# A change to a kernel

A Trainium2 kernel in raw Bass. Each change is traced through the code before it is run; then its result is given, and at the end why.

## The inputs

From the reference program:

~~~python
D_MODEL = 1024
BATCH = 1
SEQ = 256
DEPTH = 1
MOBA_HEADS = 8
MOBA_HEAD_DIM = 128
MOBA_WIDTH = MOBA_HEADS * MOBA_HEAD_DIM
MOBA_BLOCK = 256
MOBA_TOPK = 3
MOBA_QUERY_CHUNK = 64
DN_HEADS = 8
DN_KEY_DIM = 128
DN_VALUE_DIM = 128
DN_QK = DN_HEADS * DN_KEY_DIM
DN_V = DN_HEADS * DN_VALUE_DIM
DN_CONV = 4
DN_CHUNK = 64
IN_SIZES = (MOBA_WIDTH, MOBA_WIDTH, MOBA_WIDTH, DN_QK, DN_QK, DN_V, DN_V, DN_HEADS, DN_HEADS, D_MODEL, D_MODEL)
IN_WIDTH = sum(IN_SIZES)
N_EXPERTS = 64
N_GROUPS = 8
TOPK_GROUPS = 4
TOP_K = 8
EXPERT_DIM = 256
SHARED_DIM = 256
ROUTED_SCALE = 2.5
DISPATCH_BLOCK = 128
LN_EPS = 1e-5
RMS_EPS = 1e-6
L2_EPS = 1e-6
DEEPNORM_ALPHA = (2 * DEPTH) ** 0.25
DEEPNORM_BETA = (8 * DEPTH) ** -0.25
kernel_name = "moba_gdn_gated_merge_moe_deepnorm"
_drawn_inputs = setup_inputs
def setup_inputs(seed: int = 0) -> dict:
    key = jax.random.key(seed)
    ks = jax.random.split(key, 24)
    def nrm(k, shape, scale):
        return jax.random.normal(k, shape, jnp.float32) * scale
    dt = jnp.exp(jax.random.uniform(ks[4], (DEPTH, DN_HEADS), jnp.float32, math.log(1e-3), math.log(1e-1)))
    return {
        "x": nrm(ks[0], (BATCH, SEQ, D_MODEL), 1.0),
        "w_in": nrm(ks[1], (DEPTH, D_MODEL, IN_WIDTH), D_MODEL ** -0.5),
        "dn_conv_w": nrm(ks[2], (DEPTH, DN_CONV, 2 * DN_QK + DN_V), DN_CONV ** -0.5),
        "dn_a_log": jnp.log(jax.random.uniform(ks[3], (DEPTH, DN_HEADS), jnp.float32, 1.0, 16.0)),
        "dn_dt_bias": jnp.log(jnp.expm1(dt)),
        "dn_norm_w": 1.0 + nrm(ks[5], (DEPTH, DN_VALUE_DIM), 0.02),
        "w_branch_a": nrm(ks[6], (DEPTH, MOBA_WIDTH, D_MODEL), MOBA_WIDTH ** -0.5),
        "w_branch_b": nrm(ks[7], (DEPTH, DN_V, D_MODEL), DN_V ** -0.5),
        "w_out": nrm(ks[8], (DEPTH, D_MODEL, D_MODEL), D_MODEL ** -0.5 * DEEPNORM_BETA),
        "ln1_g": 1.0 + nrm(ks[9], (DEPTH, D_MODEL), 0.02),
        "ln1_b": nrm(ks[10], (DEPTH, D_MODEL), 0.02),
        "w_router": nrm(ks[11], (DEPTH, D_MODEL, N_EXPERTS), D_MODEL ** -0.5),
        "router_bias": nrm(ks[12], (DEPTH, N_EXPERTS), 0.01),
        "w_gate_e": nrm(ks[13], (DEPTH, N_EXPERTS, D_MODEL, EXPERT_DIM), D_MODEL ** -0.5),
        "w_up_e": nrm(ks[14], (DEPTH, N_EXPERTS, D_MODEL, EXPERT_DIM), D_MODEL ** -0.5),
        "w_down_e": nrm(ks[15], (DEPTH, N_EXPERTS, EXPERT_DIM, D_MODEL), EXPERT_DIM ** -0.5 * DEEPNORM_BETA),
        "w_gate_s": nrm(ks[16], (DEPTH, D_MODEL, SHARED_DIM), D_MODEL ** -0.5),
        "w_up_s": nrm(ks[17], (DEPTH, D_MODEL, SHARED_DIM), D_MODEL ** -0.5),
        "w_down_s": nrm(ks[18], (DEPTH, SHARED_DIM, D_MODEL), SHARED_DIM ** -0.5 * DEEPNORM_BETA),
        "ln2_g": 1.0 + nrm(ks[19], (DEPTH, D_MODEL), 0.02),
        "ln2_b": nrm(ks[20], (DEPTH, D_MODEL), 0.02),
    }
def setup_inputs(seed=0):
    import zlib
    import numpy as np
    out = dict(_drawn_inputs(seed))
    spreads = {}
    factors = {'dn_norm_w': 2.895, 'ln2_g': 2.837, 'ln2_b': 2.949}
    for name, (base, spread) in spreads.items():
        noise = np.random.default_rng([zlib.crc32(name.encode()), seed]).standard_normal(out[name].shape)
        drawn = base * np.exp(spread * noise) if base else spread * noise
        out[name] = __import__('jax').numpy.asarray(drawn.astype(out[name].dtype))
    for name, factor in factors.items():
        out[name] = (out[name] * factor).astype(out[name].dtype)
    return out
~~~

## The kernel

This version passes the check below. Parts that the changes do not touch are left out, as marked.

~~~python
from contextlib import ExitStack
import numpy as np
import concourse.bass as bass
from concourse import mybir
F32 = mybir.dt.float32
F32R = mybir.dt.float32r
I32 = mybir.dt.int32
BF16 = mybir.dt.bfloat16
ALU = mybir.AluOpType
ACT = mybir.ActivationFunctionType
AX = mybir.AxisListType
P = 128
D = 1024
T = 256
TT = T // P
KC = D // P
H = 8
DH = 128
NE = 64
FE = 256
# ... lines 21 to 29 left out
QK_SCALE = DH ** -0.5
# ... lines 31 to 68 left out
        self.count, self.trip = 0, None
    def did(self, instruction):
        instruction.then_inc(self.semaphore, 1)
        self.count += 1
    def settle(self):
        value = self.count
        if self.trip is not None:
            value = self.trip[0] * self.trip[1] + self.count
        self.engine.wait_ge(self.semaphore, value)
    def then(self, instruction):
        self.did(instruction)
        self.settle()
    def enter(self, i, per):
        self.trip, self.start = (i, per), self.count
    def leave(self, trips):
        per = self.trip[1]
        assert self.count - self.start == per, (self.count - self.start, per)
        self.count, self.trip = self.start + trips * per, None
# ... lines 87 to 92 left out
def build(nc, ctx, x, w_in, dn_conv_w, dn_a_log, dn_dt_bias, dn_norm_w, w_branch_a, w_branch_b, w_out, ln1_g, ln1_b,
          w_router, router_bias, w_gate_e, w_up_e, w_down_e, w_gate_s, w_up_s, w_down_s, ln2_g, ln2_b, table, out):
    def sem(name):
        return ctx.enter_context(nc.semaphore(name))
    place = {}
    def at(name, shape, offset, dtype=F32):
        t = nc.alloc_sbuf_tensor_at(name, shape, dtype, offset=offset)
        place[name] = offset + -(-int(np.prod(shape[1:])) * (2 if dtype == BF16 else 4) // 32) * 32
        return t
    SLOT = 2048
    RING = 16512
    MIXW = RING + 12 * SLOT * 4
# ... lines 105 to 116 stand in the diff
    vb = at("vb", [P, TT, H, DH], place["kd0"])
# ... lines 118 to 124 stand in the diff
    v_nat = at("v_nat", [P, TT, DH], place["qkT"])
    score = at("score", [P, 3, P], place["v_nat"])
# ... lines 127 to 136 stand in the diff
    normw = at("normw", [P, 1], place["alog"])
# ... lines 138 to 146 left out
    smx = at("smx", [P, 8], place["nbeg"])
    eps_l2 = at("eps_l2", [P, 1], place["smx"])
    eps_rms = at("eps_rms", [P, 1], place["eps_l2"])
# ... lines 150 to 156 stand in the diff
    assert END <= nc.sbuf_usable_end, (END, nc.sbuf_usable_end)
    L = at("L", [P, TT, H, P], RING + 6 * SLOT * 4)
# ... lines 159 to 173 left out
    def c(name, n=None):
        a = const[:, CONST[name][0]:CONST[name][1]]
        return a if n is None else a.rearrange("p (n c) -> p n c", n=n)
    ident = c("ident")
    bank = [ctx.enter_context(nc.psum_tensor(f"bank{i}", [P, 512], F32)) for i in range(8)]
# ... lines 179 to 185 stand in the diff
    proj_done = sem("proj_done")
    conv_step, act_done = sem("conv_step"), sem("act_done")
    v_turned, vb_done = sem("v_turned"), sem("vb_done")
    sq_done, sumsq_done, norm_act, norm_set = sem("sq_done"), sem("sumsq_done"), sem("norm_act"), sem("norm_set")
    pair_done, pair_set, kd_set = sem("pair_done"), sem("pair_set"), sem("kd_set")
    masked, lm_turned = sem("masked"), sem("lm_turned")
# ... lines 192 to 199 stand in the diff
    rout_in, shared_in, ln2_in = sem("rout_in"), [sem("gate_s_in"), sem("up_s_in"), sem("down_s_in")], sem("ln2_in")
    exp_in = [sem(f"exp_in{n}") for n in range(12)]
    x1_turned, x1T_vec, x1T_act = sem("x1_turned"), sem("x1T_vec"), sem("x1T_act")
    x1hi_set, x1lo_set = sem("x1hi_set"), sem("x1lo_set")
    log_done, logT_set, log_turned, sco_set = sem("log_done"), sem("logT_set"), sem("log_turned"), sem("sco_set")
# ... lines 205 to 213 left out
    wa_v = w_branch_a[0].rearrange("(k p) n -> p k n", p=P)
    wb_v = w_branch_b[0].rearrange("(k p) n -> p k n", p=P)
    wo_v = w_out[0].rearrange("(k p) n -> p k n", p=P)
    PAIRS, BATCH = NE // 2, 4
    x1r = at("x1r", [P, TT, 2, KC, P], place["const"], F32R)
    yr = at("yr", [P, 2, D], place["x1r"], F32R)
# ... lines 220 to 225 stand in the diff
    xg = [xg0, xg1]
    pick = at("pick", [P, TT, BATCH * SLOTS], TEMP, F32R)
# ... lines 228 to 236 left out
    w_gu_s = at("w_gu_s", [P, 2, KC, FE], MIXW)
# ... lines 238 to 251 left out
    wsum = at("wsum", [P, TT], place["top"])
# ... lines 253 to 267 stand in the diff
    PASSES = T // SLOTS
    block = ctx.enter_context(nc.Block())
    @block.sync
    def _(sp):
# ... lines 272 to 274 left out
        sp.dma_start(conv_rows[:], dn_conv_w[0].rearrange("j (c p) -> (j c) p", p=P)).then_inc(early_in, 16)
        sp.dma_start(dtb[:], dn_dt_bias[0:1, :].to_broadcast([P, H])).then_inc(vec_in, 16)
# ... lines 277 to 327 stand in the diff
        with sp.If(sp.value_load(most_i[0:1, 0:1], min_val=0, max_val=T) > SLOTS):
            with sp.Fori(1, PASSES) as q:
# ... lines 330 to 332 left out
        sp.dma_start(out[0].rearrange("(t p) d -> p t d", p=P), x_nat[:]).then_inc(out_sent, 16)
        sp.wait_ge(out_sent, 16)
    @block.tensor
    def _(pe):
# ... lines 337 to 343 stand in the diff
        pe.wait_ge(x_in, 16)
        pe.wait_ge(early_in, 48)
        for b in range(4):
            for n in range(4):
                k, t = 2 * b + n // 2, n % 2
# ... lines 349 to 356 stand in the diff
        pe.wait_ge(ab_set, 1)
# ... lines 358 to 361 left out
        pe.wait_ge(gate_vec, GATE_G)
# ... lines 363 to 385 stand in the diff
                for n in range(3):
# ... lines 387 to 463 left out
        for n in range(4):
            pe.wait_ge(rms_act, n + 1)
# ... lines 466 to 517 stand in the diff
            last.then_inc(x1_turned, 1)
# ... lines 519 to 637 left out
    def _(act):
        A = nc.scalar.activation
        act.sem_inc(act_done, 4)
        act.sem_inc(vb_done, 2)
# ... lines 642 to 654 stand in the diff
        s.then(A(g_e[:, :, 0:H], g_abs[:], ACT.Exp, scale=-1.0))
        act.wait_ge(const_set, 6)
# ... lines 657 to 662 stand in the diff
        for n in range(TT * H):
            act.wait_ge(wide_done, n // 4 + 1)
            A(edist[:, n], bank[n // 4][:, (n % 4) * P:(n % 4 + 1) * P], ACT.Abs,
              bias=ngc[:, n:n + 1]).then_inc(dist_done, 1)
# ... lines 667 to 669 left out
        A(edist[:], edist[:], ACT.Exp, scale=-1.0).then_inc(dist_done, 1)
        nc.scalar.preload_act_table_set("silu_and_others")
        act.wait_ge(gate_vec, GATE_ALL)
        with act.Fori(0, H // 2) as i:
# ... lines 674 to 686 stand in the diff
                    A(vb[:, t, bass.ds(h, 1)].rearrange("p a c -> p (a c)"), bank[6][:, t * P:(t + 1) * P], ACT.Copy,
                      scale=beta[:, t, bass.ds(h, 1)]).then_inc(vb_done, 1)
        nc.scalar.preload_act_table_set("natural_log_exp_and_others")
        act.wait_ge(act_done, 4 + 4 * H)
        with act.Fori(0, H // 2) as i:
# ... lines 692 to 700 left out
            for b in range(2):
                h = i * 2 + b
                act.wait_ge(pair_done, h + 3)
                A(kd0[:, bass.ds(h, 1)].rearrange("p a c -> p (a c)"), bank[4 + b][:, 0:P], ACT.Copy,
                  scale=e_last[:, bass.ds(h, 1)]).then_inc(kd_set, 1)
# ... lines 706 to 727 left out
        def pair(t, n):
            return t[:, 2 * n:2 * n + 2].rearrange("p h t -> p (h t)")
        for n in range(4):
            A(pair(osq, n), pair(oT, n), ACT.Square).then_inc(rms_act, 1)
        for n in range(4):
            act.wait_ge(rms_mm, n + 1)
            A(pair(osq, n), bank[4 + n][:], ACT.Ln, scale=1.0 / DH, bias=eps_rms[:]).then_inc(rms_act, 1)
# ... lines 735 to 769 stand in the diff
            A(moment[:, t, 1:2], moment[:, t, 1:2], ACT.Ln, bias=eps_ln[:]).then_inc(ln_act, 1)
            act.wait_ge(ln_act, 2 * t + 1)
            A(moment[:, t, 1:2], moment[:, t, 1:2], ACT.Exp, scale=-0.5).then_inc(ln_act, 1)
# ... lines 773 to 790 left out
        def expert_pass(q):
# ... lines 792 to 794 left out
            with act.Fori(0, NE // 8) as i:
                for m in range(4):
# ... lines 797 to 808 left out
                    for s in range(2):
                        A(yr[:, 0, s * 512:(s + 1) * 512], bank[1 + s][:], ACT.Copy,
                          scale=wslot[:, b:b + 1]).then_inc(yhi_set, 1)
# ... lines 812 to 816 left out
        for t in range(TT):
            act.wait_ge(ln2_vec, 8 * t + 5)
# ... lines 819 to 839 stand in the diff
        v.tensor_copy(conv_w[:], bank[4][:, 0:96]).then_inc(xT_vec, 1)
        dve.wait_ge(ab_done, 1)
        v.tensor_copy(abT[:], bank[5][0:16, 0:T]).then_inc(ab_set, 1)
# ... lines 843 to 851 left out
        s.then(v.scalar_tensor_tensor(decay_g[:], g_u[:], -1.0, alog[:].unsqueeze(1).to_broadcast(per_head),
                                      ALU.mult, ALU.mult))
        assert s.count == GATE_G
# ... lines 855 to 860 stand in the diff
# ... lines 861 to 863 left out
        assert s.count == GATE_CUM
# ... lines 865 to 870 stand in the diff
                                     c("tri").unsqueeze(1).to_broadcast(wide), ALU.mult, ALU.mult))
# ... lines 872 to 878 stand in the diff
            s.enter(i, 24)
            for b in range(2):
                h = i * 2 + b
                for n, first in enumerate((8, 0, 16)):
                    def tap(j):
                        return conv_w[:, bass.ds(h + (j * 24 + first), 1)]
                    dve.wait_ge(proj_done, h * 4 + (n + 1))
                    dve.wait_ge(act_done, h * 4 + (n + 1))
                    s.then(v.tensor_scalar(acc[:, n], bank[n][:, 0:T], tap(3), None, ALU.mult))
                    for d in range(1, 4):
# ... lines 889 to 894 stand in the diff
# ... lines 895 to 956 left out
        def pair(t, n):
            return t[:, 2 * n:2 * n + 2].rearrange("p h t -> p (h t)")
        for n in range(4):
            dve.wait_ge(rms_act, 9 + n)
            v.tensor_tensor(pair(oT, n), pair(oT, n), pair(osq, n), ALU.mult).then_inc(rms_vec, 1)
        for n in range(4):
# ... lines 963 to 1006 stand in the diff
# ... lines 1007 to 1014 left out
                s.then(v.tensor_scalar(x_nat[:, t], x_nat[:, t], moment[:, t, 0:1], moment[:, t, 1:2],
                                       ALU.subtract, ALU.mult))
# ... lines 1017 to 1023 stand in the diff
# ... lines 1024 to 1145 left out
~~~

## The check

Each version is built for the chip and then run in the instruction-level simulator with its race detector on. The run must end, and the outputs must be finite and agree with the reference within bounds. A version can fail by a data race, a semaphore race, a deadlock, NaN or inf, wrong values, a read of memory that it has not written, or a refusal by the build. The simulator fills memory that was never written with NaN and refuses most reads of bytes that still belong to an earlier tile.

## Change 1, to the kernel above

~~~diff
--- before.py
+++ after.py
@@ -105,12 +105,16 @@
     REST = MIXW + 32768
     ring = at("ring", [P, 12, SLOT], RING)
     mixw = at("mixw", [P, 2, 4, KC, P], MIXW)
+    xhi = at("xhi", [P, KC, T], RING, F32R)
+    xlo = at("xlo", [P, KC, T], place["xhi"], F32R)
+    whi = at("whi", [P, 4, KC, P], place["xlo"], F32R)
+    wlo = at("wlo", [P, 4, KC, P], place["whi"], F32R)
     x_nat = at("x_nat", [P, TT, D], REST)
     xT = at("xT", [P, KC, T], place["x_nat"])
     const = at("const", [P, NCONST], place["xT"])
     sga = at("sga", [P, KC, T], place["const"])
-    yaT = at("yaT", [P, H, T], place["sga"])
-    szT = at("szT", [P, H, T], place["yaT"])
+    yahi = at("yahi", [P, H, T], place["sga"], F32R)
+    szT = at("szT", [P, H, T], place["yahi"])
     kT1 = at("kT1", [P, H, P], place["szT"])
     qd1 = at("qd1", [P, H, P], place["kT1"])
     kd0 = at("kd0", [P, H, P], place["qd1"])
@@ -118,7 +122,7 @@
     TEMP = place["vb"]
     acc = at("acc", [P, 3, T], TEMP)
     v_act = at("v_act", [P, T], place["acc"])
-    conv_rows = at("conv_rows", [96, P], RING)
+    conv_rows = at("conv_rows", [96, P], place["szT"])
     w_ab = at("w_ab", [P, KC, 16], place["conv_rows"])
     kn = at("kn", [P, 2, 2 * T], TEMP)
     qkT = at("qkT", [P, 2, T], TEMP)
@@ -127,10 +131,17 @@
     prob = at("prob", [P, 3, P], place["score"])
     probT = at("probT", [P, 3, P], place["prob"])
     gtmp = at("gtmp", [P, 2, T], place["probT"])
-    merged = at("merged", [P, 2, T], place["v_nat"])
+    vT = at("vT", [P, T], place["probT"] + T * 4)
+    merged = at("merged", [P, T], TEMP)
+    mhi = at("mhi", [P, 2, T], place["merged"], F32R)
+    mlo = at("mlo", [P, 2, T], place["mhi"], F32R)
+    assert place["mlo"] <= place["probT"]
     SMALL = max(place["v_act"], place["gtmp"])
     conv_w = at("conv_w", [P, 96], SMALL)
     abT = at("abT", [16, T], place["w_ab"])
+    szhi = at("szhi", [P, H, T], place["x_nat"], F32R)
+    szlo = at("szlo", [P, H, T], place["kd0"], F32R)
+    yalo = at("yalo", [P, H, T], RING + 11 * SLOT * 4, F32R)
     ab = at("ab", [P, TT, 16], place["conv_w"])
     dtb = at("dtb", [P, H], place["ab"])
     alog = at("alog", [P, H], place["dtb"])
@@ -150,7 +161,6 @@
     one = at("one", [P, 1], place["eps_rms"])
     eps_ln = at("eps_ln", [P, 1], place["one"])
     ones = at("ones", [P, P], place["eps_ln"])
-    zeros = at("zeros", [P, 512], place["kd0"], BF16)
     stats = at("stats", [P, TT, 2, 6], place["ones"])
     moment = at("moment", [P, TT, 2], place["stats"])
     END = place["moment"]
@@ -179,7 +189,8 @@
     x_in, early_in, vec_in, ln1_in = sem("x_in"), sem("early_in"), sem("vec_in"), sem("ln1_in")
     mix_in = [[sem(f"mix_in{b}{k}") for k in range(4)] for b in range(2)]
     const_set = sem("const_set")
-    x_turned, xT_vec, xT_act = sem("x_turned"), sem("xT_vec"), sem("xT_act")
+    x_turned, xT_vec, xhi_set, xlo_set = sem("x_turned"), sem("xT_vec"), sem("xhi_set"), sem("xlo_set")
+    whi_set, wlo_set = sem("whi_set"), [sem("wlo_even_set"), sem("wlo_odd_set")]
     ab_done, ab_set = sem("ab_done"), sem("ab_set")
     gate_vec, gate_act = sem("gate_vec"), sem("gate_act")
     cum_done, wide_done, dist_done = sem("cum_done"), sem("wide_done"), sem("dist_done")
@@ -192,8 +203,12 @@
     inv_mm, inv_act, inv_vec = sem("inv_mm"), sem("inv_act"), sem("inv_vec")
     scan_mm, scan_act, scan_vec = sem("scan_mm"), sem("scan_act"), sem("scan_vec")
     rms_act, rms_vec, rms_mm = sem("rms_act"), sem("rms_vec"), sem("rms_mm")
-    att_act, att_mm, att_vec = sem("att_act"), sem("att_mm"), sem("att_vec")
-    mer_act, mer_vec = sem("mer_act"), sem("mer_vec")
+    score_done, att_vec = sem("score_done"), sem("att_vec")
+    vT_turned, p_turned, pv_done = sem("vT_turned"), sem("p_turned"), sem("pv_done")
+    qk_set, vT_set, exp_set, ga_set = sem("qk_set"), sem("vT_set"), sem("exp_set"), sem("ga_set")
+    v_set, probT_set, yahi_set, yalo_set = sem("v_set"), sem("probT_set"), sem("yahi_set"), sem("yalo_set")
+    szhi_set, szlo_set = sem("szhi_set"), sem("szlo_set")
+    gb_set, mer_vec, mhi_set, mlo_set = sem("gb_set"), sem("mer_vec"), sem("mhi_set"), sem("mlo_set")
     ln_act, ln_vec = sem("ln_act"), sem("ln_vec")
     out_sent = sem("out_sent")
     load_turn = sem("load_turn")
@@ -220,6 +235,7 @@
     xg0 = at("xg0", [P, 2, KC, P], place["szT"])
     w_rout = at("w_rout", [P, KC, NE], place["qd1"])
     r_bias = at("r_bias", [P, NE], place["w_rout"])
+    zeros = at("zeros", [P, 512], place["r_bias"], BF16)
     pos = at("pos", [P, TT, NE + 2 * BATCH], place["r_bias"])
     wgt = at("wgt", [P, TT, NE + 2 * BATCH], place["pos"])
     xg1 = at("xg1", [P, 2, KC, P], place["kd0"])
@@ -253,15 +269,19 @@
     most = at("most", [P, 1], place["wsum"])
     most_i = at("most_i", [P, 1], SMALL, I32)
     ln1v = at("ln1v", [P, 2, D], place["szT"])
-    def tiles_of(phase, h):
+    def tile_of(phase, h, k):
         def w(name):
             return w_in_v[:, :, bass.ds(COL[name] + h * P, P)]
         if phase == 0:
-            return [w("kb"), w("qb"), w("vb"), w("z")]
+            return w(("kb", "qb", "vb", "z")[k])
         if phase == 1:
-            return [w("qa"), w("ka"), w("va"), w("ga")]
-        return [w("gb"), wb_v[:, :, bass.ds(h * P, P)], wa_v[:, :, bass.ds(h * P, P)],
-                wo_v[:, bass.ds(h, 1), :].rearrange("p a (k c) -> p (a k) c", k=KC)]
+            return w(("qa", "ka", "va", "ga")[k])
+        if k == 0:
+            return w("gb")
+        if k == 1:
+            before = 0 if isinstance(h, int) and h == 0 else h - 1
+            return wo_v[:, bass.ds(before, 1), :].rearrange("p a (k c) -> p (a k) c", k=KC)
+        return (wb_v if k == 2 else wa_v)[:, :, bass.ds(h * P, P)]
     GATE_G, GATE_WIDE, GATE_CUM, GATE_ALL = 5, 6, 11, 14
     DIST_BANKS, SCAN_MM, LN_VEC = 18, 12, 16
     ROUT_SEL, ROUT_MOST = 32, 37
@@ -277,51 +297,58 @@
         sp.dma_start(alog[:], dn_a_log[0:1, :].to_broadcast([P, H])).then_inc(vec_in, 16)
         sp.dma_start(normw[:], dn_norm_w[0].rearrange("(p a) -> p a", a=1)).then_inc(vec_in, 16)
         def load(phase, i, b):
-            for k, src in enumerate(tiles_of(phase, i * 2 + b)):
-                sp.dma_start(mixw[:, b, k], src).then_inc(mix_in[b][k], 16)
+            for k in range(4):
+                sp.dma_start(mixw[:, b, k], tile_of(phase, i * 2 + b, k)).then_inc(mix_in[b][k], 16)
+        def load_freed(phase, i, b):
+            for w in wlo_set:
+                sp.wait_ge(w, i * 4 + (16 * phase + 2 * b - 2))
+            sp.sem_inc(load_turn, 1)
+            load(phase, i, b)
         for b in range(2):
             load(0, 0, b)
-        def load_weights(names, pair, b):
-            for n in names:
-                w = (w_gate_e, w_up_e, w_down_e)[n]
-                for a in range(2):
-                    src = w[0, bass.ds(pair * 2 + a, 1)].rearrange("a (p k) n -> p (a k n)", p=P)
-                    sp.dma_start(ring[:, 6 * b + 3 * a + n], src).then_inc(exp_in[6 * b + 3 * a + n], 16)
+        def load_expert(pair, b, parts):
+            for n in parts:
+                w = (w_gate_e, w_up_e, w_down_e)[n % 3]
+                src = w[0, bass.ds(pair * 2 + n // 3, 1)].rearrange("a (p k) n -> p (a k n)", p=P)
+                sp.dma_start(ring[:, 6 * b + n], src).then_inc(exp_in[6 * b + n], 16)
         for phase in range(3):
-            with sp.Fori(1 if phase == 0 else 0, H // 2) as i:
+            if phase > 0:
                 for b in range(2):
-                    sp.wait_ge(proj_done, (i * 2 + (phase * H + b - 1)) * 4)
-                    sp.sem_inc(load_turn, 1)
-                    load(phase, i, b)
+                    load_freed(phase, 0, b)
+            with sp.Fori(1, H // 2) as i:
+                for b in range(2):
+                    load_freed(phase, i, b)
             if phase == 0:
-                sp.wait_ge(ab_set, 1)
-                sp.wait_ge(xT_vec, 3)
-                sp.wait_ge(gate_vec, 1)
-                load_weights(range(3), 0, 0)
                 sp.wait_ge(scan_mm, SCAN_MM)
                 sp.dma_start(ln1v[:, 0], ln1_g[0:1, :].to_broadcast([P, D])).then_inc(ln1_in, 16)
                 sp.dma_start(ln1v[:, 1], ln1_b[0:1, :].to_broadcast([P, D])).then_inc(ln1_in, 16)
             if phase == 1:
                 sp.wait_ge(rms_vec, 8)
-                load_weights(range(3), 1, 1)
+                load_expert(1, 1, range(5))
                 sp.dma_start(w_rout[:], w_router[0].rearrange("(k p) n -> p k n", p=P)).then_inc(rout_in, 16)
                 sp.dma_start(r_bias[:], router_bias[0:1, :].to_broadcast([P, NE])).then_inc(rout_in, 16)
-        sp.wait_ge(proj_done, 4 * (3 * H - 1))
-        sp.dma_start(w_gu_s[:, 0], w_gate_s[0].rearrange("(k p) n -> p k n", p=P)).then_inc(shared_in[0], 16)
-        sp.dma_start(w_gu_s[:, 1], w_up_s[0].rearrange("(k p) n -> p k n", p=P)).then_inc(shared_in[1], 16)
-        sp.wait_ge(proj_done, 4 * 3 * H)
+        sp.wait_ge(wlo_set[1], 2 * (3 * H - 1))
+        sp.dma_start(mixw[:, 0, 1], tile_of(2, H, 1)).then_inc(mix_in[0][1], 16)
+        sp.wait_ge(wlo_set[0], 2 * 3 * H)
+        sp.wait_ge(wlo_set[1], 2 * 3 * H)
         sp.dma_start(w_d_s[:], w_down_s[0].rearrange("(c p) n -> p c n", p=P)).then_inc(shared_in[2], 16)
         sp.dma_start(ln2v[:, 0], ln2_g[0:1, :].to_broadcast([P, D])).then_inc(ln2_in, 16)
         sp.dma_start(ln2v[:, 1], ln2_b[0:1, :].to_broadcast([P, D])).then_inc(ln2_in, 16)
+        sp.dma_start(w_gu_s[:, 1], w_up_s[0].rearrange("(k p) n -> p k n", p=P)).then_inc(shared_in[1], 16)
+        sp.wait_ge(wlo_set[1], 2 * 3 * H + 1)
+        sp.dma_start(w_gu_s[:, 0], w_gate_s[0].rearrange("(k p) n -> p k n", p=P)).then_inc(shared_in[0], 16)
+        sp.wait_ge(proj_done, 4 * 3 * H + 1)
+        load_expert(0, 0, range(6))
+        load_expert(1, 1, (5,))
         def stream(first_pair, i):
             for b in range(2):
                 j = first_pair + i * 2 + b
                 sp.wait_ge(gu_done, j)
                 sp.sem_inc(load_turn, 1)
-                load_weights((0, 1), i * 2 + b, b)
+                load_expert(i * 2 + b, b, (0, 1, 3, 4))
                 sp.wait_ge(down_done, j - 1)
                 sp.sem_inc(load_turn, 1)
-                load_weights((2,), i * 2 + b, b)
+                load_expert(i * 2 + b, b, (2, 5))
         with sp.Fori(1, PAIRS // 2) as i:
             stream(0, i)
         sp.wait_ge(rout_step, ROUT_MOST)
@@ -337,7 +364,6 @@
         mm, tr = nc.tensor.matmul, nc.tensor.transpose
         pe.sem_inc(v_turned, 1)
         pe.sem_inc(pair_done, 2)
-        pe.sem_inc(att_mm, 3)
         pe.sem_inc(gu_done, 1)
         pe.sem_inc(scat_done, 1)
         pe.sem_inc(inv_mm, 12)
@@ -349,8 +375,7 @@
                 last = tr(bank[b][:, n * P:(n + 1) * P], x_nat[:, t, k * P:(k + 1) * P], ident)
             last.then_inc(x_turned, 1)
         tr(bank[4][:, 0:96], conv_rows[:], ident[0:96, 0:96]).then_inc(x_turned, 1)
-        pe.wait_ge(xT_vec, 2)
-        pe.wait_ge(xT_act, 2)
+        pe.wait_ge(xT_vec, 4)
         for k in range(KC):
             last = mm(bank[5][0:16, 0:T], w_ab[:, k, :], xT[:, k, :], start=(k == 0), stop=(k == KC - 1))
         last.then_inc(ab_done, 1)
@@ -363,23 +388,28 @@
         flat_g = decay_g[:].rearrange("p t h -> p (t h)")
         mm(bank[7][:, 0:16], c("tri"), flat_g, start=True, stop=True)
         mm(bank[7][:, 16:32], ones[:], flat_g, start=True, stop=True).then_inc(cum_done, 1)
+        pe.wait_ge(xT_vec, 5)
         pe.wait_ge(gate_vec, GATE_WIDE)
         for n in range(TT * H):
             last = mm(bank[n // 4][:, (n % 4) * P:(n % 4 + 1) * P], g_wide[:, n], c("tri"), start=True, stop=True)
             if n % 4 == 3:
                 last.then_inc(wide_done, 1)
-        def project(phase, i, b, k, dst, rhs=xT, natural=False):
-            pe.wait_ge(mix_in[b][k], i * 16 + (phase * H // 2 + 1) * 16)
-            for t in range(TT if natural else 1):
-                for kc in range(KC):
-                    if natural:
-                        last = mm(dst[:, t * P:(t + 1) * P], rhs[:, kc, t * P:(t + 1) * P], mixw[:, b, k, kc],
-                                  start=(kc == 0), stop=(kc == KC - 1))
-                    else:
-                        last = mm(dst[:, 0:T], mixw[:, b, k, kc], rhs[:, kc, :],
-                                  start=(kc == 0), stop=(kc == KC - 1))
+        def split_in(phase, i, b, k):
+            pe.wait_ge(wlo_set[k % 2], i * 4 + (16 * phase + 2 * b + k // 2 + 1))
+        def three(dst, left, right, start, stop):
+            hi, lo = 0, 1
+            for n, (l, r) in enumerate(((hi, hi), (hi, lo), (lo, hi))):
+                last = mm(dst, left[l], right[r], start=start and n == 0, stop=stop and n == 2,
+                          skip_group_check=True)
+            return last
+        def project(phase, i, b, k, dst, rhs=(xhi, xlo)):
+            split_in(phase, i, b, k)
+            for kc in range(KC):
+                last = three(dst[:, 0:T], (whi[:, k, kc], wlo[:, k, kc]), (rhs[0][:, kc, :], rhs[1][:, kc, :]),
+                             kc == 0, kc == KC - 1)
             last.then_inc(proj_done, 1)
         pe.wait_ge(dist_done, DIST_BANKS)
+        pe.wait_ge(xlo_set, 4)
         with pe.Fori(0, H // 2) as i:
             for b in range(2):
                 h = i * 2 + b
@@ -466,52 +496,92 @@
             pe.wait_ge(scan_vec, 10 if n >= 2 else 2)
             mm(bank[4 + n][:], ones[:], osq[:, 2 * n:2 * n + 2].rearrange("p a t -> p (a t)"),
                start=True, stop=True).then_inc(rms_mm, 1)
+        def prob_turn(h):
+            pe.wait_ge(att_vec, h * 9 + 7)
+            for n in range(3):
+                last = tr(bank[5][:, n * P:(n + 1) * P], prob[:, n], ident)
+            last.then_inc(p_turned, 1)
+        def prob_value(h):
+            pe.wait_ge(probT_set, h + 1)
+            pe.wait_ge(v_set, h + 1)
+            if not (isinstance(h, int) and h == 0):
+                pe.wait_ge(yalo_set, h)
+            mm(bank[6][:, 0:P], v_nat[:, 0], probT[:, 0], start=True, stop=True)
+            mm(bank[6][:, P:T], v_nat[:, 0], probT[:, 1], start=True, stop=False)
+            mm(bank[6][:, P:T], v_nat[:, 1], probT[:, 2], start=False, stop=True).then_inc(pv_done, 1)
+        def attend(i, b, first=False):
+            h = i * 2 + b
+            if not first:
+                pe.wait_ge(qk_set, h * 2)
+            project(1, i, b, 0, bank[0])
+            if not first:
+                prob_turn(h - 1)
+            project(1, i, b, 1, bank[1])
+            if not first:
+                pe.wait_ge(vT_set, h)
+            project(1, i, b, 2, bank[2])
+            if not first:
+                prob_value(h - 1)
+            pe.wait_ge(qk_set, h * 2 + 2)
+            if not first:
+                pe.wait_ge(att_vec, h * 9 - 8)
+            mm(bank[4][:, 0:P], qkT[:, 0, 0:P], qkT[:, 1, 0:P], start=True, stop=True)
+            mm(bank[4][:, P:3 * P], qkT[:, 0, P:T], qkT[:, 1, :], start=True, stop=True).then_inc(score_done, 1)
+            if not first:
+                pe.wait_ge(ga_set, h)
+            project(1, i, b, 3, bank[3])
+            pe.wait_ge(vT_set, h + 1)
+            for t in range(TT):
+                last = tr(bank[7][:, t * P:(t + 1) * P], vT[:, t * P:(t + 1) * P], ident)
+            last.then_inc(vT_turned, 1)
         pe.wait_ge(scan_vec, 12)
         pe.wait_ge(rms_act, 8)
-        with pe.Fori(0, H // 2) as i:
-            for b in range(2):
-                h = i * 2 + b
-                pe.wait_ge(att_act, h * 8 + 8)
-                project(1, i, b, 0, bank[0])
-                project(1, i, b, 1, bank[1])
-                project(1, i, b, 2, bank[2], natural=True)
-                pe.wait_ge(att_act, h * 8 + 10)
-                pe.wait_ge(att_vec, h * 9 + 1)
-                mm(bank[4][:, 0:P], qkT[:, 0, 0:P], qkT[:, 1, 0:P], start=True, stop=True)
-                mm(bank[4][:, P:3 * P], qkT[:, 0, P:T], qkT[:, 1, :], start=True, stop=True).then_inc(att_mm, 1)
-                project(1, i, b, 3, bank[3])
-                pe.wait_ge(att_vec, h * 9 + 16)
-                for n in range(3):
-                    last = tr(bank[5][:, n * P:(n + 1) * P], prob[:, n], ident)
-                last.then_inc(att_mm, 1)
-                pe.wait_ge(att_act, h * 8 + 15)
-                mm(bank[6][:, 0:P], v_nat[:, 0], probT[:, 0], start=True, stop=True)
-                mm(bank[6][:, P:T], v_nat[:, 0], probT[:, 1], start=True, stop=False)
-                mm(bank[6][:, P:T], v_nat[:, 1], probT[:, 2], start=False, stop=True).then_inc(att_mm, 1)
-        pe.wait_ge(att_act, 8 + 8 * H)
-        pe.wait_ge(rms_vec, 8)
+        attend(0, 0, first=True)
+        attend(0, 1)
+        with pe.Fori(1, H // 2) as i:
+            for b in range(2):
+                attend(i, b)
+        prob_turn(H - 1)
+        prob_value(H - 1)
+        def project_out(b):
+            wide = [w[:, 1].rearrange("p k c -> p (k c)") for w in (whi, wlo)]
+            for t in range(TT):
+                for s in range(2):
+                    last = three(bank[4 + 2 * t + s][:], [m[:, b, t * P:(t + 1) * P] for m in (mhi, mlo)],
+                                 [w[:, s * 512:(s + 1) * 512] for w in wide], False, False)
+            last.then_inc(proj_done, 1)
+        def merge(i, b, first=False):
+            h = i * 2 + b
+            if not first:
+                pe.wait_ge(gb_set, h)
+            project(2, i, b, 0, bank[0])
+            split_in(2, i, b, 1)
+            if first:
+                pe.sem_inc(proj_done, 1)
+            else:
+                pe.wait_ge(mlo_set, h)
+                project_out(1 - b)
+                pe.wait_ge(mer_vec, h * 5)
+            project(2, i, b, 2, bank[1], rhs=(szhi, szlo))
+            project(2, i, b, 3, bank[2], rhs=(yahi, yalo))
+        pe.wait_ge(vT_set, H)
+        pe.wait_ge(yalo_set, H)
+        pe.wait_ge(v_set, H)
+        pe.wait_ge(probT_set, H)
+        pe.wait_ge(szlo_set, 4)
         pe.wait_ge(const_set, 7)
         for n in range(4):
             mm(bank[4 + n][:], zeros[:, 0:P], zeros[:], start=True, stop=False, skip_group_check=True)
-        with pe.Fori(0, H // 2) as i:
-            for b in range(2):
-                h = i * 2 + b
-                pe.wait_ge(mer_act, h + 1)
-                project(2, i, b, 0, bank[0])
-                pe.wait_ge(mer_vec, h * 5 + 3)
-                project(2, i, b, 1, bank[1], rhs=szT)
-                pe.wait_ge(mer_vec, h * 5 + 5)
-                project(2, i, b, 2, bank[2], rhs=yaT)
-                pe.wait_ge(mer_vec, h * 5 + 10)
-                pe.wait_ge(mix_in[b][3], i * 16 + (H + 1) * 16)
-                wide = mixw[:, b, 3].rearrange("p k c -> p (k c)")
-                for t in range(TT):
-                    for s in range(2):
-                        last = mm(bank[4 + 2 * t + s][:], merged[:, b, t * P:(t + 1) * P],
-                                  wide[:, s * 512:(s + 1) * 512], start=False, stop=False, skip_group_check=True)
-                last.then_inc(proj_done, 1)
+        merge(0, 0, first=True)
+        merge(0, 1)
+        with pe.Fori(1, H // 2) as i:
+            for b in range(2):
+                merge(i, b)
+        pe.wait_ge(wlo_set[1], 2 * 3 * H + 1)
+        pe.wait_ge(mlo_set, H)
+        project_out(1)
         for b in range(4):
-            pe.wait_ge(ln_vec, LN_VEC if b == 0 else LN_VEC)
+            pe.wait_ge(ln_vec, LN_VEC)
             for n in range(4):
                 k, t = 2 * b + n // 2, n % 2
                 last = tr(bank[b][:, n * P:(n + 1) * P], x_nat[:, t, k * P:(k + 1) * P], ident)
@@ -642,13 +712,18 @@
         act.sem_inc(norm_act, 4)
         act.sem_inc(kd_set, 2)
         act.sem_inc(inv_act, 8)
-        act.sem_inc(att_act, 8)
-        act.sem_inc(mer_act, 1)
         act.sem_inc(hidT_set, 1)
         nc.scalar.preload_act_table_set("natural_log_exp_and_others")
-        for b in (1, 3):
-            act.wait_ge(x_turned, b + 1)
-            A(xT[:, 2 * b:2 * b + 2].rearrange("p k t -> p (k t)"), bank[b][:], ACT.Copy).then_inc(xT_act, 1)
+        for b in range(4):
+            act.wait_ge(xT_vec, b + 1)
+            A(xhi[:, 2 * b:2 * b + 2], xT[:, 2 * b:2 * b + 2], ACT.Copy).then_inc(xhi_set, 1)
+        def split_first(b, value, k):
+            act.wait_ge(mix_in[b][k], value)
+            A(whi[:, k].rearrange("p k c -> p (k c)"), mixw[:, b, k].rearrange("p k c -> p (k c)"),
+              ACT.Copy).then_inc(whi_set, 1)
+        def split_next(phase, i, b, k):
+            act.wait_ge(proj_done, i * 8 + (4 * (H * phase + b) + k + 1))
+            split_first(1 - b, i * 16 + 16 * (H // 2 * phase + 1 + b), k)
         act.wait_ge(vec_in, 48)
         act.wait_ge(gate_vec, 3)
         s = Steps(act, gate_act)
@@ -657,6 +732,8 @@
         s.did(A(g_e[:, :, 0:H], g_e[:, :, 0:H], ACT.Ln, bias=one[:]))
         s.did(A(alog[:], alog[:], ACT.Exp))
         s.did(A(g_e[:, :, H:16], ab[:, :, H:16], ACT.Exp, scale=-1.0))
+        for k in range(4):
+            split_first(0, 16, k)
         act.wait_ge(gate_vec, GATE_CUM)
         s.did(A(e_last[:], e_last[:], ACT.Exp))
         s.did(A(nbeg[:], gcl[:, 0], ACT.Exp))
@@ -674,13 +751,15 @@
             for b in range(2):
                 h = i * 2 + b
                 for n in range(2):
+                    split_next(0, i, b, n)
                     act.wait_ge(conv_step, h * 12 + (12 + 4 * (n + 1)))
                     A(kq[:, bass.ds(h, 1), n * T:(n + 1) * T].rearrange("p a t -> p (a t)"), acc[:, n],
                       ACT.Silu).then_inc(act_done, 1)
+                split_next(0, i, b, 2)
                 act.wait_ge(conv_step, h * 12 + 24)
                 act.wait_ge(v_turned, h + 1)
                 A(v_act[:], acc[:, 2], ACT.Silu).then_inc(act_done, 1)
-                act.wait_ge(proj_done, h * 4 + 4)
+                split_next(0, i, b, 3)
                 A(szT[:, bass.ds(h, 1)].rearrange("p a t -> p (a t)"), bank[3][:, 0:T], ACT.Silu).then_inc(act_done, 1)
                 act.wait_ge(v_turned, h + 2)
                 for t in range(TT):
@@ -735,35 +814,69 @@
         act.wait_ge(rms_act, 8)
         for n in range(4):
             A(pair(osq, n), pair(osq, n), ACT.Exp, scale=-0.5).then_inc(rms_act, 1)
+        for n in range(4):
+            act.wait_ge(rms_vec, n + 5)
+            A(pair(szhi, n), pair(szT, n), ACT.Copy).then_inc(szhi_set, 1)
+        def prob_out(h):
+            if not (isinstance(h, int) and h == 0):
+                act.wait_ge(pv_done, h)
+            act.wait_ge(p_turned, h + 1)
+            A(probT[:].rearrange("p a c -> p (a c)"), bank[5][:, 0:3 * P], ACT.Copy).then_inc(probT_set, 1)
+        def value_out(h):
+            act.wait_ge(pv_done, h + 1)
+            A(yahi[:, bass.ds(h, 1)].rearrange("p a t -> p (a t)"), bank[6][:, 0:T], ACT.Copy).then_inc(yahi_set, 1)
+        def attend(i, b, first=False):
+            h = i * 2 + b
+            for n in range(2):
+                split_next(1, i, b, n)
+                if n == 0 and not first:
+                    act.wait_ge(score_done, h)
+                A(qkT[:, n], bank[n][:, 0:T], ACT.Copy).then_inc(qk_set, 1)
+            if not first:
+                prob_out(h - 1)
+            split_next(1, i, b, 2)
+            if not first:
+                act.wait_ge(vT_turned, h)
+            A(vT[:], bank[2][:, 0:T], ACT.Copy).then_inc(vT_set, 1)
+            if not first:
+                value_out(h - 1)
+            act.wait_ge(att_vec, h * 9 + 4)
+            A(prob[:, 0], score[:, 0], ACT.Exp, bias=smx[:, 2:3], accum_out=smx[:, 4:5]).then_inc(exp_set, 1)
+            A(prob[:, 1:3].rearrange("p a c -> p (a c)"), score[:, 1:3].rearrange("p a c -> p (a c)"), ACT.Exp,
+              bias=smx[:, 3:4], accum_out=smx[:, 5:6]).then_inc(exp_set, 1)
+            split_next(1, i, b, 3)
+            if not first:
+                act.wait_ge(att_vec, h * 9)
+            A(gtmp[:, 0], bank[3][:, 0:T], ACT.Exp, scale=-1.0).then_inc(ga_set, 1)
+            act.wait_ge(vT_turned, h + 1)
+            A(v_nat[:].rearrange("p t c -> p (t c)"), bank[7][:, 0:T], ACT.Copy).then_inc(v_set, 1)
         nc.scalar.preload_act_table_set("exp_and_others")
-        with act.Fori(0, H // 2) as i:
-            for b in range(2):
-                h = i * 2 + b
-                act.wait_ge(att_mm, h * 3 + 1)
-                for n in range(2):
-                    act.wait_ge(proj_done, h * 4 + (4 * H + 1 + n))
-                    A(qkT[:, n], bank[n][:, 0:T], ACT.Copy).then_inc(att_act, 1)
-                act.wait_ge(att_mm, h * 3 + 3)
-                act.wait_ge(proj_done, h * 4 + (4 * H + 3))
-                A(v_nat[:].rearrange("p t c -> p (t c)"), bank[2][:, 0:T], ACT.Copy).then_inc(att_act, 1)
-                act.wait_ge(att_vec, h * 9 + 13)
-                A(prob[:, 0], score[:, 0], ACT.Exp, bias=smx[:, 2:3], accum_out=smx[:, 4:5]).then_inc(att_act, 1)
-                A(prob[:, 1:3].rearrange("p a c -> p (a c)"), score[:, 1:3].rearrange("p a c -> p (a c)"), ACT.Exp,
-                  bias=smx[:, 3:4], accum_out=smx[:, 5:6]).then_inc(att_act, 1)
-                act.wait_ge(proj_done, h * 4 + (4 * H + 4))
-                act.wait_ge(att_vec, h * 9 + 9)
-                A(gtmp[:, 0], bank[3][:, 0:T], ACT.Exp, scale=-1.0).then_inc(att_act, 1)
-                act.wait_ge(att_mm, h * 3 + 5)
-                A(probT[:].rearrange("p a c -> p (a c)"), bank[5][:, 0:3 * P], ACT.Copy).then_inc(att_act, 1)
-                act.wait_ge(att_mm, h * 3 + 6)
-                A(yaT[:, bass.ds(h, 1)].rearrange("p a t -> p (a t)"), bank[6][:, 0:T], ACT.Copy).then_inc(att_act, 1)
-        act.wait_ge(att_vec, 9 + 9 * H)
-        with act.Fori(0, H // 2) as i:
-            for b in range(2):
-                h = i * 2 + b
-                act.wait_ge(proj_done, h * 4 + (8 * H + 1))
-                act.wait_ge(mer_vec, h * 5 + 3)
-                A(gtmp[:, 0], bank[0][:, 0:T], ACT.Exp, scale=-1.0).then_inc(mer_act, 1)
+        attend(0, 0, first=True)
+        attend(0, 1)
+        with act.Fori(1, H // 2) as i:
+            for b in range(2):
+                attend(i, b)
+        prob_out(H - 1)
+        value_out(H - 1)
+        def merge(i, b, tiles=range(4)):
+            h = i * 2 + b
+            act.wait_ge(proj_done, i * 8 + (4 * (2 * H + b) + 1))
+            if isinstance(h, int) and h == 0:
+                act.wait_ge(att_vec, 9 * H)
+            else:
+                act.wait_ge(mer_vec, h * 5 - 2)
+            A(gtmp[:, 0], bank[0][:, 0:T], ACT.Exp, scale=-1.0).then_inc(gb_set, 1)
+            for k in tiles:
+                split_next(2, i, b, k)
+            act.wait_ge(mer_vec, h * 5 + 5)
+            A(mhi[:, b], merged[:], ACT.Copy).then_inc(mhi_set, 1)
+        for b in range(2):
+            merge(0, b)
+        with act.Fori(1, H // 2 - 1) as i:
+            for b in range(2):
+                merge(i, b)
+        merge(H // 2 - 1, 0)
+        merge(H // 2 - 1, 1, tiles=(1,))
         nc.scalar.preload_act_table_set("natural_log_exp_and_others")
         for t in range(TT):
             act.wait_ge(ln_vec, 8 * t + 5)
@@ -819,21 +932,30 @@
             A(moment[:, t, 1:2], moment[:, t, 1:2], ACT.Ln, bias=eps_ln[:]).then_inc(ln2_act, 1)
             act.wait_ge(ln2_act, 2 * t + 1)
             A(moment[:, t, 1:2], moment[:, t, 1:2], ACT.Exp, scale=-0.5).then_inc(ln2_act, 1)
+    @block.gpsimd
+    def _(pool):
+        def split_second(b, value, k):
+            pool.wait_ge(whi_set, value)
+            nc.gpsimd.tensor_tensor(wlo[:, k], mixw[:, b, k], whi[:, k].bitcast(F32), ALU.subtract).then_inc(
+                wlo_set[1], 1)
+        with pool.Fori(0, 3 * H // 2) as i:
+            for b in range(2):
+                for k in (1, 3):
+                    split_second(b, i * 8 + (4 * b + k + 1), k)
+        split_second(0, 4 * 3 * H + 1, 1)
     @block.vector
     def _(dve):
         v = nc.vector
         dve.sem_inc(conv_step, 12)
         dve.sem_inc(norm_set, 2)
         dve.sem_inc(pair_set, 12)
-        dve.sem_inc(att_vec, 9)
-        dve.sem_inc(mer_vec, 5)
         dve.sem_inc(hid_set, 1)
         dve.sem_inc(ylo_set, 2)
         dve.sem_inc(drop_set, 2)
         for t, value in ((ones[:], 1.0), (one[:], 1.0), (eps_l2[:], L2_EPS), (eps_rms[:], RMS_EPS),
                          (eps_ln[:], LN_EPS), (smx[:], 0.0)):
             v.memset(t, value).then_inc(const_set, 1)
-        for b in (0, 2):
+        for b in range(4):
             dve.wait_ge(x_turned, b + 1)
             v.tensor_copy(xT[:, 2 * b:2 * b + 2].rearrange("p k t -> p (k t)"), bank[b][:]).then_inc(xT_vec, 1)
         dve.wait_ge(x_turned, 5)
@@ -855,6 +977,11 @@
         s.did(v.tensor_copy(g_wide[:], decay_g[:].rearrange("p t h -> p (t h)").unsqueeze(2).to_broadcast(
             [P, TT * H, P])))
         assert s.count == GATE_WIDE
+        for b in range(4):
+            dve.wait_ge(xhi_set, b + 1)
+            dve.wait_ge(xT_vec, b + 1)
+            part = slice(2 * b, 2 * b + 2)
+            v.tensor_tensor(xlo[:, part], xT[:, part], xhi[:, part].bitcast(F32), ALU.subtract).then_inc(xlo_set, 1)
         s.then(v.tensor_scalar(beta[:], g_e[:, :, H:16], 1.0, None, ALU.add))
         s.then(v.reciprocal(beta[:], beta[:]))
         dve.wait_ge(cum_done, 1)
@@ -865,6 +992,13 @@
         dve.wait_ge(gate_act, 6)
         s.did(v.scalar_tensor_tensor(nbeg[:], nbeg[:], -1.0, beta[:].rearrange("p t h -> p (t h)"),
                                      ALU.mult, ALU.mult))
+        def split_second(b, value, k):
+            dve.wait_ge(whi_set, value)
+            v.tensor_tensor(wlo[:, k], mixw[:, b, k], whi[:, k].bitcast(F32), ALU.subtract).then_inc(wlo_set[0], 1)
+        def split_next(phase, i, b, k):
+            split_second(1 - b, i * 8 + (4 * (H * phase + b + 1) + k + 1), k)
+        for k in (0, 2):
+            split_second(0, k + 1, k)
         dve.wait_ge(dist_done, 19)
         wide = [P, TT * H, P]
         s.did(v.scalar_tensor_tensor(AT[:].rearrange("p t h c -> p (t h) c"), edist[:], QK_SCALE,
@@ -872,7 +1006,7 @@
         s.did(v.tensor_tensor(L[:].rearrange("p t h c -> p (t h) c"), edist[:],
                               c("strict").unsqueeze(1).to_broadcast(wide), ALU.mult))
         assert s.count == GATE_ALL
-        dve.wait_ge(xT_vec, 3)
+        dve.wait_ge(xT_vec, 5)
         s = Steps(dve, conv_step)
         s.count = 12
         with dve.Fori(0, H // 2) as i:
@@ -889,6 +1023,8 @@
                         f = s.then if d < 3 else s.did
                         f(v.scalar_tensor_tensor(acc[:, n, d:T], bank[n][:, 0:T - d], tap(3 - d), acc[:, n, d:T],
                                                  ALU.mult, ALU.add))
+                    if n != 1:
+                        split_next(0, i, b, n)
             s.leave(H // 2)
         def row(t, h):
             return t[:, bass.ds(h, 1)].rearrange("p a c -> p (a c)")
@@ -963,44 +1099,71 @@
             dve.wait_ge(rms_vec, n + 1)
             v.scalar_tensor_tensor(pair(szT, n), pair(oT, n), normw[:], pair(szT, n), ALU.mult,
                                    ALU.mult).then_inc(rms_vec, 1)
+        for n in range(4):
+            dve.wait_ge(szhi_set, n + 1)
+            v.tensor_tensor(pair(szlo, n), pair(szT, n), pair(szhi, n).bitcast(F32), ALU.subtract).then_inc(szlo_set, 1)
         s = Steps(dve, att_vec)
-        s.count = 9
-        with dve.Fori(0, H // 2) as i:
-            s.enter(i, 18)
-            for b in range(2):
-                h = i * 2 + b
-                dve.wait_ge(att_mm, h * 3 + 4)
-                dve.wait_ge(att_act, h * 8 + 5)
-                s.then(v.scalar_tensor_tensor(score[:].rearrange("p a c -> p (a c)"), bank[4][:, 0:3 * P], QK_SCALE,
-                                              c("causal"), ALU.mult, ALU.add))
-                s.did(v.tensor_reduce(smx[:, 0:1], score[:, 0], AX.X, ALU.max))
-                s.then(v.tensor_reduce(smx[:, 1:2], score[:, 1:3].rearrange("p a c -> p (a c)"), AX.X, ALU.max))
-                s.did(v.tensor_scalar(smx[:, 2:4], smx[:, 0:2], -1.0, None, ALU.mult))
-                dve.wait_ge(att_act, h * 8 + 13)
-                s.then(v.reciprocal(smx[:, 6:8], smx[:, 4:6]))
-                s.did(v.tensor_scalar(prob[:, 0], prob[:, 0], smx[:, 6:7], None, ALU.mult))
-                flat = prob[:, 1:3].rearrange("p a c -> p (a c)")
-                s.did(v.tensor_scalar(flat, flat, smx[:, 7:8], None, ALU.mult))
-                dve.wait_ge(att_act, h * 8 + 14)
-                s.then(v.tensor_scalar(gtmp[:, 0], gtmp[:, 0], 1.0, None, ALU.add))
-                s.did(v.reciprocal(row(sga, h), gtmp[:, 0]))
-            s.leave(H // 2)
+        def value_low(h):
+            dve.wait_ge(yahi_set, h + 1)
+            v.tensor_tensor(row(yalo, h), bank[6][:, 0:T], row(yahi, h).bitcast(F32), ALU.subtract).then_inc(
+                yalo_set, 1)
+        def attend(i, b, first=False):
+            h = i * 2 + b
+            split_next(1, i, b, 0)
+            if not first:
+                value_low(h - 1)
+            dve.wait_ge(score_done, h + 1)
+            s.then(v.scalar_tensor_tensor(score[:].rearrange("p a c -> p (a c)"), bank[4][:, 0:3 * P], QK_SCALE,
+                                          c("causal"), ALU.mult, ALU.add))
+            s.did(v.tensor_reduce(smx[:, 0:1], score[:, 0], AX.X, ALU.max))
+            s.then(v.tensor_reduce(smx[:, 1:2], score[:, 1:3].rearrange("p a c -> p (a c)"), AX.X, ALU.max))
+            s.did(v.tensor_scalar(smx[:, 2:4], smx[:, 0:2], -1.0, None, ALU.mult))
+            split_next(1, i, b, 2)
+            dve.wait_ge(exp_set, h * 2 + 2)
+            s.then(v.reciprocal(smx[:, 6:8], smx[:, 4:6]))
+            s.did(v.tensor_scalar(prob[:, 0], prob[:, 0], smx[:, 6:7], None, ALU.mult))
+            flat = prob[:, 1:3].rearrange("p a c -> p (a c)")
+            s.did(v.tensor_scalar(flat, flat, smx[:, 7:8], None, ALU.mult))
+            dve.wait_ge(ga_set, h + 1)
+            s.then(v.tensor_scalar(gtmp[:, 0], gtmp[:, 0], 1.0, None, ALU.add))
+            s.did(v.reciprocal(row(sga, h), gtmp[:, 0]))
+        attend(0, 0, first=True)
+        attend(0, 1)
+        with dve.Fori(1, H // 2) as i:
+            s.enter(i - 1, 18)
+            for b in range(2):
+                attend(i, b)
+            s.leave(H // 2 - 1)
+        value_low(H - 1)
+        s.settle()
         s2 = Steps(dve, mer_vec)
-        s2.count = 5
-        s.settle()
-        with dve.Fori(0, H // 2) as i:
-            s2.enter(i, 10)
-            for b in range(2):
-                h = i * 2 + b
-                dve.wait_ge(mer_act, h + 2)
-                s2.then(v.tensor_scalar(gtmp[:, 0], gtmp[:, 0], 1.0, None, ALU.add))
-                s2.then(v.reciprocal(gtmp[:, 0], gtmp[:, 0]))
-                dve.wait_ge(proj_done, h * 4 + (8 * H + 2))
-                s2.did(v.tensor_tensor(gtmp[:, 1], bank[1][:, 0:T], gtmp[:, 0], ALU.mult))
-                dve.wait_ge(proj_done, h * 4 + (8 * H + 3))
-                s2.then(v.tensor_tensor(merged[:, b], bank[2][:, 0:T], row(sga, h), ALU.mult))
-                s2.did(v.tensor_tensor(merged[:, b], merged[:, b], gtmp[:, 1], ALU.add))
-            s2.leave(H // 2)
+        def merge(i, b, last=False):
+            h = i * 2 + b
+            dve.wait_ge(gb_set, h + 1)
+            s2.then(v.tensor_scalar(gtmp[:, 0], gtmp[:, 0], 1.0, None, ALU.add))
+            s2.then(v.reciprocal(gtmp[:, 0], gtmp[:, 0]))
+            if not last:
+                split_next(2, i, b, 0)
+            dve.wait_ge(proj_done, i * 8 + (4 * (2 * H + b) + 3))
+            s2.did(v.tensor_tensor(gtmp[:, 1], bank[1][:, 0:T], gtmp[:, 0], ALU.mult))
+            if not last:
+                split_next(2, i, b, 2)
+            dve.wait_ge(proj_done, i * 8 + (4 * (2 * H + b) + 4))
+            if not (isinstance(h, int) and h == 0):
+                dve.wait_ge(mlo_set, h)
+            s2.then(v.tensor_tensor(merged[:], bank[2][:, 0:T], row(sga, h), ALU.mult))
+            s2.did(v.tensor_tensor(merged[:], merged[:], gtmp[:, 1], ALU.add))
+            dve.wait_ge(mhi_set, h + 1)
+            v.tensor_tensor(mlo[:, b], merged[:], mhi[:, b].bitcast(F32), ALU.subtract).then_inc(mlo_set, 1)
+        for b in range(2):
+            merge(0, b)
+        with dve.Fori(1, H // 2 - 1) as i:
+            s2.enter(i - 1, 10)
+            for b in range(2):
+                merge(i, b)
+            s2.leave(H // 2 - 2)
+        merge(H // 2 - 1, 0)
+        merge(H // 2 - 1, 1, last=True)
         def layer_norm(done, act_sem, gb):
             s = Steps(dve, done)
             for t in range(TT):
@@ -1017,7 +1180,7 @@
                 s.then(v.tensor_tensor(x_nat[:, t], x_nat[:, t], gb[:, 0], ALU.mult))
                 s.then(v.tensor_tensor(x_nat[:, t], x_nat[:, t], gb[:, 1], ALU.add))
             assert s.count == LN_VEC
-        dve.wait_ge(proj_done, 12 * H)
+        dve.wait_ge(proj_done, 12 * H + 1)
         dve.wait_ge(ln1_in, 32)
         layer_norm(ln_vec, ln_act, ln1v)
         for b in (0, 2):
~~~

### Trace

**1. The diff, hunk by hunk.**
- Layout: `xhi`, `xlo`, `whi`, `wlo` go in ring slots 0 to 5. `yaT` becomes `yahi`. `conv_rows` moves behind `szT`. New buffers are `vT`, one `merged`, `mhi`/`mlo`, `szhi`, `szlo` and `yalo`. `zeros` moves behind `r_bias`.
- Semaphores: `xhi_set`, `xlo_set`, `whi_set`, two `wlo_set`, and new attention and merge sets replace `xT_act`, `att_*` and `mer_act`.
- `tile_of` replaces `tiles_of`, and phase 2 tile 1 is now `w_out` of the head before.
- SP: `load_freed` waits on `wlo_set`; expert loads are moved and renamed.
- PE: split float32r projections, rotated attention, and a merge with a late `project_out`.
- ACT: `split_first`/`split_next` write `whi` one head ahead, also inside the phase 0 loop.
- Pool: a new block writes odd tiles of `wlo`.
- DVE: `xlo`, even tiles of `wlo`, `szlo`, `yalo` and `mlo`. The final wait becomes `12 * H + 1`.

**2. Ring layout.** A slot is 2048*4 = 8192 bytes. `xhi` is slot 0, `xlo` slot 1, `whi` (4*8*128*4 = 16384) slots 2 and 3, `wlo` slots 4 and 5. `L` starts at slot 6. The old program loaded expert pair 0 into slots 0 to 5 once `ab_set`, `xT_vec` 3 and `gate_vec` 1 were reached, so only `conv_rows`, `w_ab` and `abT` lived there. These now sit in `kT1` (512+512+1024 = 2048 of 4096 bytes). `yalo` is slot 11. `load_expert(1, 1, range(5))` fills slots 6 to 10 only, and part 5 follows `proj_done` 97. No overlap arises.

**3. TEMP layout.** `v_nat` ends at TEMP+3072, `score` at 4608, `prob` at 6144, `probT` at 7680. `vT` is at 8704, which is `gtmp[:, 1]`, and attention uses only `gtmp[:, 0]`. `mlo` ends at TEMP+5120, under the asserted 7680. `zeros` takes `kd0`+2304 to +3328, clear of `szlo`, which starts after `kd0`. Its memset is in lines left out.

**4. Split counts.** Each head adds 4 to `whi_set` and 2 to each `wlo_set`. PE waits `i * 4 + 16 * phase + 2 * b + k // 2 + 1`: for head 0 k=2 that is 2, for phase 1 head 3 k=0 it is 16+4+2+1 = 23 = 2*11+1. Pool's value is `i * 8 + (4 * b + k + 1)`, last main value 96, then 97. ACT makes 24 heads times 4 plus one, which is 97. These agree.

**5. Reuse of `whi[:, k]` and `mixw`.** ACT waits for `proj_done` of the same tile of the current head before it overwrites. PE waited for `wlo`, so the subtract has read `whi` already. `load_freed` for global head g waits 2*(g-1), which covers head g-2, the last user of that buffer. Both close.

**6. Does SP deliver each head in time for a split that runs one head ahead?** The ACT value is `i * 16 + 16 * (H // 2 * phase + 1 + b)` on `mix_in[1-b][k]`.
- First trip, i=0, b=0: `mix_in[1][0]` >= 16, met by `load(0, 0, 1)`.
- i=0, b=1: `mix_in[0][0]` >= 32, met by `load_freed(0, 1, 0)`, which needs both `wlo_set` >= 2. Head 0 supplies that.
- Middle, i=2, b=1: 32+32 = 64, the load of head 6 at i=3, b=0. It needs `wlo_set` >= 10, heads 0 to 4. Met.
- Last, i=3, b=1 (head 7): 48+32 = 80.

Buffer 0 has received heads 0, 2, 4 and 6, that is 64. The fifth load is global head 8, issued by `load_freed(1, 0, 0)` at the top of phase 1.

**7. What stands before that load on SP?** After phase 0's `Fori(1, H // 2)`, SP runs `if phase == 0: sp.wait_ge(scan_mm, SCAN_MM)` with `SCAN_MM = 12`, then the two `ln1v` loads, and only then phase 1. So head 8 is requested only after `scan_mm` 12.

**8. Can `scan_mm` reach 12 while ACT waits for 80?** ACT's wait is in `split_next(0, i, b, n)` with n=0, before the `Silu` that writes `kq` of head 7. ACT therefore does not issue that head's four `act_done` increments. Its next stage begins with `act.wait_ge(act_done, 4 + 4 * H)`, and `kd0` is written after that. PE's opening preloads are fully printed and contain no `scan_mm`. The scan matmuls themselves are left out. However, this wait guards `ln1v`, placed over `kT1` and `qd1`, whose per-head data includes head 7 and needs its `kq`. SP's wait must come after the last read of those buffers, so it cannot be met with head 7 unfinished.

**9. Does the old ordering explain the passing version?** There ACT did no prefetch in the phase 0 loop, and PE first needed phase 1's tiles after the scan. SP could wait for the scan before loading them. The new ACT prefetch reverses that dependence: SP waits for the scan, the scan for ACT, ACT for SP's load. No line breaks the cycle.

**10. Phase 1 to 2.** SP waits `rms_vec` 8 there, reached before attention. ACT needs head 16's tile only at attention head 7. That boundary is sound.

**11. The merge start.** `project(2, 0, 0, 0, bank[0])` is followed by `split_in` and a bare `pe.sem_inc(proj_done, 1)`. The Trainium skill's PSUM page says that a sequencer-only increment can fire while a matmul is in flight. ACT waits `proj_done` >= 65 for `bank[0]`, and the bare increment can supply the 65th. That is a possible semaphore race, much later in the run.

**12. Tail.** `proj_done` ends at 64+32+1 = 97, matching `12 * H + 1`. The final `mix_in[0][1]` is 16*13 = 208, equal to 48+160. These agree.

**13. Weighing.** The cycle of steps 6 to 8 does not depend on timing and is met at head 7 of phase 0. The race of step 11 lies beyond it and is never reached. The forecast is a deadlock: ACT waits for `mix_in[0][0]` >= 80, SP for `scan_mm` >= 12.

Verdict before the run: it deadlocks (chance of passing: 4 in 100).

### Result

The version deadlocked.

~~~text
DeadlockException: Deadlock detected!
simulate(): machine quiescent with 8 timeline(s) still parked — deadlock:
  Core 0: ACT waits for SP, SP waits for PE, PE waits for ACT.
  The program has branches, so an instruction said to be still to come may never run.
  Core 0: ACT is stuck at I-3225 (Activation, kernel.py:722): mix_in00 (Sem104) is 64 and must be >= 80. SP I-249 (DMACopy, kernel.py:301) would add 16, but comes 3 instructions after I-244, where SP is stuck; 3 more instructions would add to it.
  Core 0: SP is stuck at I-244 (DMACopy, kernel.py:323): scan_mm (Sem144) is 0 and must be >= 12. PE I-1086 (Matmult, kernel.py:475) would add 1, but comes 119 instructions after I-5639, where PE is stuck; 11 more instructions would add to it.
  Core 0: PE is stuck at I-5639 (FusedRegOps, just before kernel.py:424): act_done (Sem129) is 32 and must be >= 35. ACT I-3152 (Activation, kernel.py:756) adds 1 on each pass of its loop, and ACT is stuck in that loop at I-3225; 7 more instructions would add to it.
  Core 0: DVE is stuck at I-4401 (TensorTensor, kernel.py:997): whi_set (Sem117) is 32 and must be >= 33. ACT I-3138 (Activation, kernel.py:722) adds 1 on each pass of its loop, and ACT is stuck in that loop at I-3225; 44 more instructions would add to it.
  Core 0: PL is stuck at I-4125 (TensorTensor, kernel.py:939): whi_set (Sem117) is 32 and must be >= 34. ACT I-3138 (Activation, kernel.py:722) adds 1 on each pass of its loop, and ACT is 
~~~

## Trying a fix

Steps 6 to 8 found this cycle: ACT holds `mix_in00` at 64 of 80, SP `scan_mm` at 0 of 12, PE `act_done` at 32 of 35. Head 8's load must precede the scan wait. Step 11's bare `proj_done` increment needs a wait for 65.

~~~diff
--- before.py
+++ after.py
@@ -316,11 +316,11 @@
                 for b in range(2):
                     load_freed(phase, 0, b)
+            if phase == 1:
+                sp.wait_ge(scan_mm, SCAN_MM)
+                sp.dma_start(ln1v[:, 0], ln1_g[0:1, :].to_broadcast([P, D])).then_inc(ln1_in, 16)
+                sp.dma_start(ln1v[:, 1], ln1_b[0:1, :].to_broadcast([P, D])).then_inc(ln1_in, 16)
             with sp.Fori(1, H // 2) as i:
                 for b in range(2):
                     load_freed(phase, i, b)
-            if phase == 0:
-                sp.wait_ge(scan_mm, SCAN_MM)
-                sp.dma_start(ln1v[:, 0], ln1_g[0:1, :].to_broadcast([P, D])).then_inc(ln1_in, 16)
-                sp.dma_start(ln1v[:, 1], ln1_b[0:1, :].to_broadcast([P, D])).then_inc(ln1_in, 16)
             if phase == 1:
                 sp.wait_ge(rms_vec, 8)
@@ -558,4 +558,5 @@
             split_in(2, i, b, 1)
             if first:
+                pe.wait_ge(proj_done, 8 * H + 1)
                 pe.sem_inc(proj_done, 1)
             else:
~~~

SP now requests heads 8 and 9 on `wlo_set` 14 and 16, both reached in phase 0, so ACT can finish head 7 and the scan can run before the `ln1v` loads. Head 10 is first needed in attention. The new PE wait for 65 is met by its own 64 + 1 projections. All counts stay. The remaining risk is in left-out lines, chiefly the memset of the moved `zeros` and the users of ring slot 11. Chance of passing: 80 in 100.

The patched version passed the check.

The pass confirms that the cycle of waits is gone; the patched version was not run on a chip. Loading heads 8 and 9 first cures it. The second hunk orders the bare increment after the counted one but stalls PE until the first merge projection completes; no run tested it alone. "must precede the scan wait" is too strong: the splits for head 8 could also be put off from head 7's trip until after the scan. That takes ACT and DVE both, since DVE's `split_next` in the same trip waits for `whi_set` 33 before the rest of head 7's convolution.

## Why change 1 failed

The deciding rule comes from the code: an engine's queue cannot pass its own unmet wait. Before the change SP held the same scan wait, but ACT had no `mix_in` wait in the phase 0 loop, and phase 1's weights were first needed after the scan. A chip would hang too, since the Trainium skill's page on debugging hangs lists unsatisfiable semaphore waits as a cause.

The trace in hindsight. The forecast was right, and steps 6 to 8 decided it. One detail of step 1 is false, without effect on the verdict: it lists `att_*` as replaced, but `att_vec` stays. Step 8 inferred from the overlay of `ln1v` that the scan needs head 7, because the scan matmuls are left out; the message bears this out, with PE parked before the scan on a count that head 7 would supply. Step 11's possible race was not reached in the failing run. The patched version keeps the bare `pe.sem_inc(proj_done, 1)`, but behind a wait for the 65th count, so it is ordered after the increment that ACT's wait counts.

To carry over. When a change makes one engine prefetch across a phase boundary, find the load that its last trip needs and check that no wait ahead of that load on the issuing queue depends on work that comes after the engine's wait for it, in that trip or later.
